# A change to a kernel

A Trainium2 kernel in raw Bass. Each change is traced through the code before it is run; then its result is given, and at the end why.

## The inputs

From the reference program:

~~~python
D_MODEL = 1024
BATCH = 1
SEQ = 512
DEPTH = 2
DEC_BATCH = 1
DEC_SEQ = 32
PAST_LEN = 256
CHUNK = 64
N_META = 16
A_HEADS = 8
A_NOPE = 64
A_ROPE = 32
A_V = 64
A_LORA = 256
ROPE_THETA = 10000.0
B_QHEADS = 8
B_KVHEADS = 2
B_G = B_QHEADS // B_KVHEADS
B_HD = 64
B_WINDOW = 128
B_WCHUNKS = B_WINDOW // CHUNK
C_HEADS = 4
C_DK = 128
C_DV = 256
C_LOWRANK = 16
C_TAU = 16.0
C_BLOCK = 16
D_FF = 4 * D_MODEL
N_BRANCH = 3
Q_BLOCK = 128
EPS = 1e-6
NEG = -1e30
SPLITS = (A_HEADS * A_NOPE, A_HEADS * A_ROPE, A_LORA, A_ROPE,
          B_QHEADS * B_HD, B_KVHEADS * B_HD, B_KVHEADS * B_HD,
          C_HEADS * C_DK, C_HEADS * C_DK, C_HEADS * C_DV, C_LOWRANK, C_HEADS * C_DV,
          N_BRANCH * D_MODEL)
D_IN = sum(SPLITS)
kernel_name = 'hybrid_mla_swa_gla_stream_step'
_drawn_inputs = setup_inputs
def setup_inputs(seed: int = 0) -> dict:
    key = jax.random.key(seed)
    ks = iter(jax.random.split(key, 32))
    def nrm(shape, scale=1.0):
        return scale * jax.random.normal(next(ks), shape, jnp.float32)
    def gain(shape):
        return 1.0 + 0.05 * jax.random.normal(next(ks), shape, jnp.float32)
    win = min(B_WINDOW, PAST_LEN)
    return {
        'x_prompt': nrm((BATCH, SEQ, D_MODEL)),
        'x_sample': nrm((DEC_BATCH, DEC_SEQ, D_MODEL)),
        'cache_A_ckv': nrm((DEPTH, DEC_BATCH, PAST_LEN, A_LORA)),
        'cache_A_krope': nrm((DEPTH, DEC_BATCH, PAST_LEN, A_ROPE)),
        'cache_A_meta_ckv': nrm((DEPTH, DEC_BATCH, N_META, A_LORA)),
        'cache_A_meta_krope': nrm((DEPTH, DEC_BATCH, N_META, A_ROPE)),
        'cache_B_k': nrm((DEPTH, DEC_BATCH, win, B_KVHEADS, B_HD)),
        'cache_B_v': nrm((DEPTH, DEC_BATCH, win, B_KVHEADS, B_HD)),
        'cache_B_meta_k': nrm((DEPTH, DEC_BATCH, N_META, B_KVHEADS, B_HD)),
        'cache_B_meta_v': nrm((DEPTH, DEC_BATCH, N_META, B_KVHEADS, B_HD)),
        'state_C': nrm((DEPTH, DEC_BATCH, C_HEADS, C_DK, C_DV), 0.5),
        'meta_tokens': nrm((N_META, D_MODEL)),
        'g_pre_mix': gain((DEPTH, D_MODEL)),
        'w_in': nrm((DEPTH, D_MODEL, D_IN), D_MODEL ** -0.5),
        'g_kv': gain((DEPTH, A_LORA)),
        'w_uk': nrm((DEPTH, A_LORA, A_HEADS, A_NOPE), A_LORA ** -0.5),
        'w_uv': nrm((DEPTH, A_LORA, A_HEADS, A_V), A_LORA ** -0.5),
        'b_sinks': nrm((DEPTH, B_QHEADS), 0.5),
        'w_alpha': nrm((DEPTH, C_LOWRANK, C_HEADS * C_DK), C_LOWRANK ** -0.5),
        'b_alpha': nrm((DEPTH, C_HEADS * C_DK), 0.1),
        'g_gla': gain((DEPTH, C_DV)),
        'w_up_a': nrm((DEPTH, A_HEADS * A_V, D_MODEL), (A_HEADS * A_V) ** -0.5),
        'w_up_b': nrm((DEPTH, B_QHEADS * B_HD, D_MODEL), (B_QHEADS * B_HD) ** -0.5),
        'w_up_c': nrm((DEPTH, C_HEADS * C_DV, D_MODEL), (C_HEADS * C_DV) ** -0.5),
        'w_out': nrm((DEPTH, D_MODEL, D_MODEL), D_MODEL ** -0.5),
        'g_post_mix': gain((DEPTH, D_MODEL)),
        'g_pre_mlp': gain((DEPTH, D_MODEL)),
        'w_ff1': nrm((DEPTH, D_MODEL, D_FF), D_MODEL ** -0.5),
        'w_ff2': nrm((DEPTH, D_FF, D_MODEL), D_FF ** -0.5),
        'g_post_mlp': gain((DEPTH, D_MODEL)),
    }
def setup_inputs(seed=0):
    import zlib
    import numpy as np
    out = dict(_drawn_inputs(seed))
    spreads = {}
    factors = {'b_sinks': 8.0}
    for name, (base, spread) in spreads.items():
        noise = np.random.default_rng([zlib.crc32(name.encode()), seed]).standard_normal(out[name].shape)
        drawn = base * np.exp(spread * noise) if base else spread * noise
        out[name] = jnp.asarray(drawn.astype(out[name].dtype))
    for name, factor in factors.items():
        out[name] = (out[name] * factor).astype(out[name].dtype)
    return out
~~~

## The kernel

This version passes the check below. Parts that the changes do not touch are left out, as marked.

~~~python
import concourse.bass as bass
from concourse import mybir
from contextlib import ExitStack
import numpy as np
F32 = mybir.dt.float32
F32R = mybir.dt.float32r
ALU = mybir.AluOpType
ACT = mybir.ActivationFunctionType
AX = mybir.AxisListType
P = 128
D = 1024
KD = D // P
SEQ, META, DEC = 512, 16, 32
T = SEQ + META + DEC
HALF = T // 2
DEPTH = 2
# ... lines 17 to 22 left out
WIN = 128
# ... lines 24 to 39 left out
def plan_units():
# ... lines 41 to 56 left out
    ff1 = [[("ff1", 8 * g + n) for n in range(8)] for g in range(4)]
    ff2 = [[("ff2", 8 * g + n) for n in range(8)] for g in range(4)]
    units += ff1[0] + ff1[1] + ff2[0] + ff1[2] + ff2[1] + ff1[3] + ff2[2] + ff2[3]
    return units
UNITS = plan_units()
NU = len(UNITS)
UIDX = {u: n for n, u in enumerate(UNITS)}
STRASSEN = range(2 * KD, 4 * KD, 2)
ADJOINED = STRASSEN[-2:]
HALF_GROUPS = range(2, 6)
LAST_TWO = (24, 28)
KINDS = UNITS + [(kind, n) for n in STRASSEN for kind in ("ff1 even", "ff1 odd", "ff1 sums")] + [
    ("ff2 two", 4 * g + d) for g in HALF_GROUPS for d in range(4)] + [("ff2 two", n) for n in LAST_TWO]
KIDX = {u: n for n, u in enumerate(KINDS)}
def run_order():
    two = {g: [KIDX["ff2 two", 4 * g + d] for d in range(4)] for g in HALF_GROUPS}
# ... lines 73 to 81 left out
    return (2, 4) if kind in ("up_a", "up_b", "ff2 two") else (1, KD)
# ... lines 83 to 99 left out
class Steps:
# ... lines 101 to 105 left out
    def done(self, engine, name=None):
        self.count[engine] += 1
        if name is not None:
            key = engine, self.layer, name
            assert key not in self.seen, key
            self.seen[key] = self.count[engine]
        return 1
    def mark(self, engine, name):
        self.seen[engine, self.layer, name] = self.count[engine]
    def at(self, engine, name, layer):
        if self.known is None:
            return 1
        return self.known[engine, layer, name]
def build(nc, io, known):
    st = Steps(known)
    ctx = ExitStack()
    with ctx:
# ... lines 123 to 126 left out
        def at(name, shape, dt, offset):
            size = 4 * int(np.prod(shape[1:]))
            assert offset + size <= 229344, (name, offset + size)
            return nc.alloc_sbuf_tensor_at(name, shape, dt, offset=offset)
# ... lines 131 to 134 left out
        row = 4 * T
# ... lines 136 to 144 left out
        work = place["next"]
        BASE, MLP, MIX, EDGE = range(0, 3), range(3, 5), range(5, 9), range(9, 13)
        SUMS = 13
# ... lines 148 to 152 left out
        def split_set(name, n, off):
            return (at(name + "_raw", [P, n, T], F32, off), at(name + "_lo", [P, n, T], F32R, off),
                    at(name + "_hi", [P, n, T], F32R, off + n * row))
        h_raw, h_lo, h_hi = split_set("h", KD, r_h)
        oc_raw, oc_lo, oc_hi = split_set("oc", KD, r_oc)
        hid0 = split_set("hid0", KD, r_oc)
        hid1 = split_set("hid1", KD, work)
# ... lines 160 to 165 stand in the diff
        s1_hi = at("s1_hi", [P, 512], F32R, r_sig + 4096)
        sums = [(by_k(s_raw[0]), by_k(s_lo[0]), by_k(s1_hi)), (by_k(s_raw[1]), by_k(s_lo[1]), h_hi[:, 0:4, HALF:HALF + 128]),
                (h_raw[:, 0:4, HALF:HALF + 128], h_lo[:, 0:4, HALF:HALF + 128], h_lo[:, 0:4, HALF + 128:HALF + 256])]
        h_free = at("h_free", [P, KD, T], F32, r_h + 8 * row)
        mix = at("mix", [P, KD, T], F32, work + 16 * row)
        facc = at("facc", [P, KD, T], F32, work + 16 * row)
        nsum = at("nsum", [P, 4, T], F32, work + 24 * row + 2 * 8192)
# ... lines 173 to 268 left out
        pe_done, act_done, dve_done, pool_done = (sem(n) for n in ("pe_done", "act_done", "dve_done", "pool_done"))
# ... lines 270 to 332 left out
        def program(block):
            H = (slice(0, HALF), slice(HALF, T))
            def A(e, n, layer=None):
                return st.at(e, n, st.layer if layer is None else layer)
# ... lines 337 to 354 left out
            def ready_names(kind, n, k):
# ... lines 356 to 364 left out
                lo = y_engine_of_lo(k) if s == "y" else "dve" if s == "oc" else "pool"
# ... lines 366 to 370 left out
            plan = []
# ... lines 372 to 433 left out
            def layer_plan(l):
# ... lines 435 to 532 left out
                for u in RUN[next(dn):]:
                    kind, n = KINDS[u]
                    if u in V_MLP:
                        continue
                    if kind == "ff1 sums":
                        plan.append((l, ("strassen", u)))
                        continue
# ... lines 540 to 547 stand in the diff
                        plan.extend([(l, ("after", v, 1)) for v in V_MLP[0:2]] + [(l, ("free",))])
                        plan.extend([(l, ("half", v, 1)) for v in V_MLP[2:]])
                if l + 1 < DEPTH:
                    lap(l, "post_mlp", "next", (l, U_MLP), (l + 1, V_NEXT))
                    plan.append((l, ("spill",)))
                else:
                    lap(l, "post_mlp", None, (l, U_MLP), (l, []))
# ... lines 555 to 579 left out
                done_at[l_, u] = now
            for l_ in range(DEPTH):
                for n in STRASSEN:
                    for kind in ("ff1 even", "ff1 odd"):
                        begun_at[l_, KIDX[kind, n]], done_at[l_, KIDX[kind, n]] = (v[l_, KIDX["ff1 sums", n]] for v in (begun_at, done_at))
            weights = [v for u in RUN for v in ([u - 2, u - 1] if KINDS[u][0] == "ff1 sums" else [u])]
            to_split = [v for u in RUN for v in ([u, u - 2, u - 1] if KINDS[u][0] == "ff1 sums" else [u])]
# ... lines 587 to 593 stand in the diff
                    if kind == "ff2" and n >= 24:
                        return [*MLP, *BASE] if u == U_MLP[0] else [*MLP, *BASE, EDGE[3]] if u in U_MLP else [*BASE]
                    return [*BASE, *MLP]
                return [*EDGE, *BASE] if u < LAP + 2 else [*BASE]
            slot_of, slot_before, free_at, last_user = {}, {}, [0.0] * len(w_at), [None] * len(w_at)
            for l_ in range(DEPTH):
                for u in weights:
# ... lines 601 to 603 left out
                    free_at[slot], last_user[slot] = done_at[l_, u], (l_, u)
            loads, loaded = {}, [0] * len(w_at)
            for key in slot_of:
                loaded[slot_of[key]] += 32 if KINDS[key[1]][0] == "ff2 two" else 16
                loads[key] = loaded[slot_of[key]]
            guard_of = {}
            for l_ in range(DEPTH):
# ... lines 611 to 617 stand in the diff
                        guard_of[l_, u] = (l_ if u > LAP + 2 else l_ - 1, KIDX["ff1 sums", STRASSEN[-1]])
            full, split = [], [(l_, u) for l_ in range(DEPTH) for u in to_split][LAP:]
            now, summed_for = 0, -1
            begun, crossing, held = False, False, False
            on_dve = {(0, u) for u in range(LAP)} | {(l_, u) for l_ in range(DEPTH) for u in range(LAP, UIDX["qr", 0])}
            for l_, step in plan:
                if step == ("strassen", KIDX["ff1 sums", ADJOINED[0]]):
                    for v in (0, -2, -1):
                        key = split.pop(0)
                        assert key == (l_, KIDX["ff1 sums", ADJOINED[1]] + v), key
                        assert v == 0 or done_at[slot_before[key]] + 2 <= now, key
                        full.append((l_, ("w", key[1])))
                full.append((l_, step))
                if step[0] == "rstd" and l_ >= 0 and step[1:] in (("post_mix", 0), ("post_mlp", 0)):
                    crossing = True
                if step[0] == "tokens" and step[2:] == (1, 2):
# ... lines 634 to 640 stand in the diff
                now += {"half": 1, "dense": 2, "pair": 2, "strassen": 3.5}.get(step[0], 0)
                if step == ("half", LAP - 1, 0) and l_ == 0:
                    begun = True
                most = {"half": 0 if step[1:] and step[1] in U_B else 1, "dense": 2 if len(step) == 2 else 0, "splits": 1, "free": 2, "pair": 0, "strassen": 4}[step[0]]
                if step[0] == "dense" and KINDS[step[1]][0] == "ff2 two":
                    most = 4
                if held:
                    most = 0
                while begun and split and most:
                    key = split[0]
                    was = slot_before.get(key)
                    g_ = guard_of.get(key)
                    if KINDS[key[1]][0] == "ff1 sums":
                        n = KINDS[key[1]][1]
                        earlier = [slot_before[key[0], key[1] - i] for i in (1, 2)]
                        if summed_for < key[0] or n == ADJOINED[1] or (n > STRASSEN[0] and done_at[key[0], KIDX["ff1 sums", n - 2]] > now):
# ... lines 657 to 662 stand in the diff
                        break
                    full.append((key[0], ("w", key[1])))
                    if crossing:
                        on_dve.add(key)
                    assert now + 2 <= begun_at[key], (key, now, begun_at[key])
                    split.pop(0)
                    most -= 1
# ... lines 670 to 673 left out
            for i, key in enumerate(halves):
                l_, u, o, hf = key
# ... lines 676 to 740 left out
            def _(sp):
                xs = io["x"].rearrange("(k p) t -> p k t", p=P)
                def load_x(hf):
                    for g in range(2):
                        sp.dma_start(x[:, 4 * g:4 * g + 4, H[hf]], xs[:, 4 * g:4 * g + 4, H[hf]]).then_inc(x_loaded[2 * hf + g], 16)
                def load(l, u):
                    slot, (kind, n) = slot_of[l, u], KINDS[u]
                    if kind == "ff2 two":
                        g, d = n // 4, n % 4
                        for o in range(2):
                            at_w = l * NU + UIDX["ff2", 8 * (g // 2) + 2 * d + o]
                            sp.dma_start(wraw[slot][:, 512 * o:512 * o + 512], io["w"][at_w][:, 512 * (g % 2):512 * (g % 2) + 512]).then_inc(w_loaded[slot], 16)
                        return
                    v = UIDX["ff1", n + (kind == "ff1 odd")] if kind.startswith("ff1 ") else u
                    sp.dma_start(wraw[slot][:, :], io["w"][l * NU + v]).then_inc(w_loaded[slot], 16)
                def spread_keys(l, first):
                    if first == 0:
                        sp.wait_ge(dve_done, A("dve", "rope k", l))
                        sp.wait_ge(a_loaded["a_kr"], 32 * (l + 1))
                    else:
                        sp.wait_ge(dve_done, A("dve", "qrot 1", l))
                        sp.wait_ge(act_done, A("act", "qraw 1", l))
                    for h in range(first, first + 4):
                        sp.dma_start(k_cat[64:128, h, :], k_rope[64:128, :]).then_inc(k_spread, 16)
                sp.dma_start(const[:, 0:CONST_FIRST], io["const"][:, 0:CONST_FIRST]).then_inc(ones_loaded, 16)
# ... lines 766 to 773 left out
                sp.dma_start(const[:, CONST_FIRST:CONST_LOADED], io["const"][:, CONST_FIRST:CONST_LOADED]).then_inc(rest_loaded, 16)
                sp.dma_start(par[:, :].rearrange("p (a n) -> p a n", a=DEPTH), io["par"].rearrange("a p n -> p a n")).then_inc(par_loaded, 16)
                sp.wait_ge(rest_loaded, 16)
                sp.dma_start(w_alpha[96:112, :], io["w_alpha"][0]).then_inc(par_loaded, 16)
                for l, u in list(slot_of)[LAP:]:
                    if slot_before[l, u] is not None:
                        pl, pu = slot_before[l, u]
                        sp.wait_ge(pe_done, A("pe", f"dense {pu}", pl))
# ... lines 782 to 787 stand in the diff
                        sp.dma_start(io["c_out"][bass.ds(l, 1)].rearrange("a (k p) n -> p (a k) n", p=P), ckv[:, :, :]).then_inc(latent_stored, 16)
                    if KINDS[u] in (("gate_c", 0), ("up_c", 0)):
                        spread_keys(l, 0 if KINDS[u][0] == "gate_c" else 4)
                    if KINDS[u] == ("gate_c", 1):
                        sp.wait_ge(dve_done, A("dve", "krot", l))
                        sp.dma_start(io["kr_out"][bass.ds(l, 1)].rearrange("a p n -> (a p) n"), kra[64:96, :]).then_inc(latent_stored, 16)
                    if KINDS[u] == ("up_c", 1):
                        sp.wait_ge(pe_done, A("pe", f"gla z {C_HEADS - 1}", l))
                        m0 = CONST["mask_s"][0]
                        sp.dma_start(const[64:64 + MIXED, m0:m0 + 320], io["const"][0:MIXED, m0:m0 + 320]).then_inc(mask_loaded, 16)
                    if KINDS[u] == ("up_c", 2):
                        sp.wait_ge(dve_done, A("dve", "prep a 13", l))
                        sp.wait_ge(pool_done, A("pool", "meta zero", l))
                        by_pair = va_48[META:2 * META, :].rearrange("p (t a n) -> p t a n", t=4, a=2)
                        for a in range(2):
                            sp.dma_start(va_meta[META * a:META * a + META, :, a, :], by_pair[:, :, a, :]).then_inc(meta_spread, 16)
                    if KINDS[u] == ("out", 0) and l + 1 < DEPTH:
                        sp.wait_ge(pe_done, A("pe", f"gla z {C_HEADS - 1}", l))
                        sp.wait_ge(dve_done, A("dve", "a shift 12", l))
                        sp.dma_start(w_alpha[96:112, :], io["w_alpha"][l + 1]).then_inc(par_loaded, 16)
                ys = io["y_out"].rearrange("(k p) t -> p k t", p=P)
                for hf in range(2):
                    for g in range(2):
                        sp.wait_ge(dve_done, A("dve", f"x post_mlp {4 * g + 3} {hf}", DEPTH - 1))
                        sp.dma_start(ys[:, 4 * g:4 * g + 4, H[hf]], x[:, 4 * g:4 * g + 4, H[hf]]).then_inc(last_stored, 16)
                sp.wait_ge(last_stored, 64)
                sp.wait_ge(latent_stored, 32 * DEPTH)
            @block.tensor
            def _(pe):
# ... lines 817 to 826 left out
                def dense_unit(u, hfs):
# ... lines 828 to 860 left out
                    for o in range(nout):
                        for hf in hfs:
                            wait_bank(u, o, hf)
                            key = (l, src, n // 8 if kind == "ff2" else 8 + n // 4 if kind == "ff2 two" else 0, hf if halved else 0)
                            fresh = key not in first_use
                            first_use.add(key)
                            for k in range(kt):
                                if fresh and halved:
                                    which, at_l = ("next", l - 1) if src == "h" else ("pre_mlp", l)
                                    pe.wait_ge(act_done, A("act", f"{which} hi {k} {hf}", at_l))
                                    pe.wait_ge(dve_done, A("dve", f"{which} lo {k} {hf}", at_l))
# ... lines 872 to 881 left out
                def strassen(u):
                    n = KINDS[u][1]
                    for v in (u - 2, u - 1):
                        pe.wait_ge(act_done, A("act", f"w hi {v}"))
                        pe.wait_ge(pool_done, A("pool", f"w lo {v}"))
# ... lines 887 to 899 left out
                    def token_sum(i):
                        if n == STRASSEN[0]:
                            pe.wait_ge(act_done, A("act", f"t hi {i}"))
                            if i == 3:
                                pe.wait_ge(pool_done, A("pool", "t lo 3"))
                            else:
                                pe.wait_ge(dve_done, A("dve", f"t lo {i}"))
# ... lines 907 to 912 left out
                    pe.wait_ge(dve_done, A("dve", f"w lo {u}"))
# ... lines 914 to 1212 left out
                def prep_b(s):
                    if s == 0:
                        pe.wait_ge(act_done, A("act", f"evac {UIDX['vb', 0]} 0 1"))
# ... lines 1216 to 1226 left out
                def b_scores(i):
                    if i > 0:
                        pe.wait_ge(dve_done, A("dve", f"b turned {i - 1} 1"))
                    else:
# ... lines 1231 to 1233 left out
                        pe.wait_ge(dve_done, A("dve", f"evac {UIDX['qb', 3]} 0 1"))
                        pe.wait_ge(b_loaded, 48 * (l + 1))
                    for g in range(B_G):
                        qc = slice(128 * i, 128 * i + 128) if i < 4 else slice(META0, T)
                        rows = P if i < 4 else MIXED
                        for n_ in range(1 if i < 4 else 2):
                            for t in range(2):
                                r64 = slice(64 * t, 64 * t + 64)
                                if i < 4:
                                    a, nk = KB_WIN[i], key_count("b", i)
                                    key = kb_win[r64, a:a + nk] if i < 3 else kb[r64, SEQ - 192:SAMP0]
                                    c0 = 208 * (g % 2)
                                else:
                                    o, key = ((0, kb_c[r64, :]), (WIN + META, kb[r64, META0:T]))[n_]
# ... lines 1248 to 1317 left out
            def _(act):
# ... lines 1319 to 1324 left out
                def w_hi(u):
                    if KINDS[u][0] == "ff1 sums":
                        for i, (raw, _, hi) in enumerate(sums):
                            act.wait_ge(dve_done, A("dve", f"sum {i} {u}"))
                            act.activation(hi, raw, ACT.Copy).then_inc(act_done, st.done("act", f"w hi {u} {i}"))
# ... lines 1330 to 1335 left out
                    act.activation(whi[slot][:, :], wraw[slot][:, :], ACT.Copy).then_inc(act_done, st.done("act", f"w hi {u}"))
                def strassen(u):
                    for i, parts in enumerate(((f"early early {u}", f"evac {u} 0 1"), (f"late late {u}", f"evac {u} 1 0"))):
                        n = KINDS[u][1] + i
                        for part in parts:
                            act.wait_ge(dve_done, A("dve", part))
                        t = hid1[0][:, n % 8, :]
                        link(act.activation(t, t, ACT.Relu))
# ... lines 1344 to 1357 stand in the diff
                def link(ins, name=None):
                    ins.then_inc(act_done, st.done("act", name))
                    act.wait_ge(act_done, st.count["act"])
                def evac(u, hfs):
                    kind, n = KINDS[u]
                    if kind.startswith("gate"):
                        if hfs[0] == 0:
# ... lines 1365 to 1385 left out
                    for hf in hfs:
# ... lines 1387 to 1411 left out
                        elif kind == "ff1":
                            g = n // 8
                            if hf == 0:
                                if g >= 2 and n % 8 == 0:
                                    act.wait_ge(pe_done, A("pe", f"dense {UIDX['ff2', 8 * (g - 2) + 7]}"))
# ... lines 1417 to 1436 left out
                def to_rstd(which, hf):
                    act.wait_ge(pe_done, A("pe", f"ms {which} {hf}"))
                    if which in ("pre_mlp", "next") and l >= 0:
                        act.wait_ge(dve_done, A("dve", f"nrm {'post_mix' if which == 'pre_mlp' else 'post_mlp'} {KD - 1} {hf}"))
# ... lines 1441 to 1461 left out
                def spill():
# ... lines 1463 to 1465 left out
                    else:
                        act.wait_ge(x_back, 16 * (l + 1))
                        act.wait_ge(dve_done, A("dve", f"x post_mlp {KD - 1} 1"))
# ... lines 1469 to 1560 left out
                def prep_a(s):
# ... lines 1562 to 1589 left out
                    if s not in ("square", "load", "load cache", 0) and prep_evac(s) == "act":
# ... lines 1591 to 1608 left out
                        else:
                            for i, (_, _, n, dst) in enumerate(VA_TILES[s - 10]):
                                act.activation(dst, ps[0:n, pair.start + i, :], ACT.Copy).then_inc(
# ... lines 1612 to 1646 left out
                for l, step in order:
# ... lines 1648 to 1674 left out
                    elif step[0] == "prep_b":
                        if step[1] == 0:
                            act.wait_ge(pe_done, A("pe", f"a values {len(jobs) - 1}"))
                            act.wait_ge(act_done, A("act", f"evac {UIDX['vb', 0]} 0 1"))
                            meta = vb[:, META0:SAMP0].rearrange("p (a n) -> p a n", a=1).to_broadcast([P, 3, META])
                            act.activation(vb_keys[:, :, CHUNK:CHUNK + META], meta, ACT.Copy).then_inc(act_done, st.done("act"))
                            late = vb[:, 128:384].rearrange("p (a n) -> p a n", a=2)[:, :, CHUNK:128]
                            act.activation(vb_keys[:, 1:3, 0:CHUNK], late, ACT.Copy).then_inc(act_done, st.done("act", "b keys"))
                            for dst, name in ((kb_c, "b_k"), (vb_c, "b_v")):
                                act.dma_start(dst[:, :], io[name][bass.ds(l, 1)].rearrange("a p n -> (a p) n")).then_inc(b_loaded, 16)
                            act.wait_ge(dve_done, A("dve", f"evac {UIDX['kb', 0]} 0 1"))
                            for i, n in ((0, 128), (1, 192), (2, 192)):
                                first = max(128 * i - CHUNK, 0)
                                act.activation(kb_win[:, KB_WIN[i]:KB_WIN[i] + n], kb[:, first:first + n], ACT.Copy).then_inc(act_done, st.done("act"))
# ... lines 1689 to 1698 left out
                        if step[1] == 1:
                            act.wait_ge(pe_done, A("pe", "b vtok"))
                            act.activation(v_own[:, :, :].rearrange("p a n -> p (a n)"), ps[:, T0, :], ACT.Copy).then_inc(act_done, st.done("act", "b vtok"))
# ... lines 1702 to 1707 left out
                    elif step[0] == "split_y":
# ... lines 1709 to 1711 left out
                        if step[1] == KD - 2:
                            act.wait_ge(pool_done, A("pool", "y lo 5"))
                            act.wait_ge(dve_done, A("dve", f"y lo {KD - 1}"))
# ... lines 1715 to 1719 left out
            def _(dve):
                def link(ins, name=None):
                    ins.then_inc(dve_done, st.done("dve", name))
                    dve.wait_ge(dve_done, st.count["dve"])
                def w_lo(u):
                    slot = slot_of[l, u]
                    dve.wait_ge(act_done, A("act", f"w hi {u}"))
                    dve.tensor_tensor(wlo[slot][:, :], wraw[slot][:, :], whi[slot][:, :].bitcast(F32), ALU.subtract
                                      ).then_inc(dve_done, st.done("dve", f"w lo {u}"))
                def weight_sums(u):
                    n = KINDS[u][1]
                    even, odd = (wraw[slot_of[l, v]] for v in (u - 2, u - 1))
                    for v in (u - 2, u - 1):
                        dve.wait_ge(w_loaded[slot_of[l, v]], loads[l, v])
                    if n > STRASSEN[0]:
                        dve.wait_ge(pe_done, A("pe", f"half {KIDX['ff1 sums', n - 2]} 0 1"))
                    a11, a12, a21, a22 = (t[:, first:first + 512] for t in (even, odd) for first in (0, 512))
                    link(dve.tensor_tensor(s_raw[0][:, :], a21, a22, ALU.add), f"sum 0 {u}")
                    link(dve.tensor_tensor(s_raw[1][:, :], s_raw[0][:, :], a11, ALU.subtract), f"sum 1 {u}")
                    dve.tensor_tensor(sums[2][0], by_k(a12), sums[1][0], ALU.subtract).then_inc(dve_done, st.done("dve", f"sum 2 {u}"))
                    dve.tensor_tensor(a21, a11, a21, ALU.subtract).then_inc(dve_done, st.done("dve", f"s3 {u}"))
                def sum_lows(u):
                    for i, (raw, lo, hi) in enumerate(sums):
# ... lines 1743 to 1749 stand in the diff
                        dve.wait_ge(act_done, A("act", f"t hi {j}"))
# ... lines 1751 to 1769 stand in the diff
                    kept = {i: h_free[:, j:j + 2, HALF + 128:HALF + 268] for j, i in ((0, 5), (2, 6))}
                    low, mid, top = (bank(u, *at_) for at_ in ((0, 0), (0, 1), (1, 0)))
                    even, odd = hid1[0][:, n % 8, :], hid1[0][:, n % 8 + 1, :]
                    by_two = lambda t: t.rearrange("p (a n) -> p a n", a=2)
                    def keep(i, src):
                        dve.wait_ge(pe_done, A("pe", f"product {i} {u}"))
                        dve.tensor_copy(kept[i], by_two(src)).then_inc(dve_done, st.done("dve", f"kept {i} {u}"))
                    def add_kept(i, src, dst, after, name):
                        dve.wait_ge(pe_done, A("pe", after))
                        dve.wait_ge(dve_done, A("dve", f"kept {i} {u}"))
                        dve.tensor_tensor(by_two(dst), kept[i], by_two(src), ALU.add).then_inc(dve_done, st.done("dve", name))
                    dve.wait_ge(pe_done, A("pe", f"dense {KIDX['ff2 two', 4 * (n // 4 - 2) + 3]}"))
# ... lines 1782 to 1784 left out
                    dve.tensor_tensor(even[:, H[0]], even[:, H[0]], top, ALU.add).then_inc(dve_done, st.done("dve", f"early early {u}"))
# ... lines 1786 to 1793 left out
                    dve.tensor_tensor(odd[:, H[0]], odd[:, H[0]], top, ALU.add).then_inc(dve_done, st.done("dve", f"evac {u} 1 0"))
                    if n == ADJOINED[0]:
                        sum_lows(KIDX["ff1 sums", ADJOINED[1]])
                def add_square(u, hf, o=0):
# ... lines 1798 to 1802 left out
                    if n >= 1:
                        total = nsum[:, 0, H[hf]]
                        dve.tensor_tensor(total, total, nsum[:, 2, H[i % 2]], ALU.add).then_inc(dve_done, st.done("dve", f"sum {which} {n} {hf}"))
# ... lines 1806 to 1811 left out
                def add_later(u, hf, o=0):
                    add_waiting()
                    waiting.append((u, hf, o))
                def evac(u, outs, hfs):
# ... lines 1816 to 1821 left out
                    for o in (range(outs_of(kind)[0]) if outs is None else outs):
                        for hf in hfs:
# ... lines 1824 to 1869 left out
                            elif kind in ("up_a", "up_b"):
                                dve.wait_ge(act_done, A("act", f"sig {UIDX['gate_' + kind[-1], n + o]} {hf}"))
# ... lines 1872 to 1878 left out
                            elif kind == "ff2":
                                g, m = n // 8, n % 8
                                if g == 0:
                                    if m == 0 and hf == 0:
                                        dve.wait_ge(dve_done, A("dve", f"x post_mix {KD - 1} 1"))
                                    ins = dve.tensor_copy(facc[:, m, c], src)
                                else:
                                    if hf == 0:
                                        dve.wait_ge(dve_done, A("dve", f"evac {KIDX['ff2 two', 4 * HALF_GROUPS[-1] + m // 2]} {m % 2} 1"))
# ... lines 1888 to 1897 left out
                def add_square_x(which, j, hf):
# ... lines 1899 to 1901 left out
                    if j >= 1:
                        total = nsum[:, 1, :]
                        dve.tensor_tensor(total, total, nsum[:, square_at(j), :], ALU.add).then_inc(dve_done, st.done("dve", f"sum {which} {j} {hf}"))
# ... lines 1905 to 1908 left out
                def norm(which, hf, j):
                    src = norm_src[which]
                    pre = None if which == "post_mlp" and l + 1 == DEPTH else "pre_mlp" if which == "post_mix" else "next"
                    if j == 0:
                        add_waiting()
                        dve.wait_ge(act_done, A("act", f"rstd {which} {hf}"))
                        if which == "post_mix":
                            dve.wait_ge(x_back, 16 * (l + 1))
                            dve.wait_ge(act_done, A("act", f"evac {UIDX['out', KD - 1]} 0 {hf}"))
                        else:
                            dve.wait_ge(dve_done, A("dve", f"evac {UIDX['ff2', 31]} 0 {hf}"))
                    for k in (2 * j, 2 * j + 1):
                        t = src[:, k, H[hf]]
                        dve.scalar_tensor_tensor(t, t, p_("g_" + which, k), rstd[:, H[hf]], ALU.mult, ALU.mult
                                                 ).then_inc(dve_done, st.done("dve", f"nrm {which} {k} {hf}"))
                    if pre and j >= 1:
                        add_square_x(pre, j - 1, hf)
                    two = slice(2 * j, 2 * j + 2)
# ... lines 1927 to 1929 left out
                def tokens(which, hf, part):
# ... lines 1931 to 1938 left out
                    def lo(k, n):
# ... lines 1940 to 1961 left out
                def gla(h, s):
# ... lines 1963 to 1972 left out
                    if s.startswith("v lev"):
# ... lines 1974 to 1978 left out
                        for m in PAIR[i]:
                            keys, tail, late = level_parts(m)
                            two = keys.rearrange("p (b g c t) -> p b g c t", b=2, c=2, t=m)
# ... lines 1982 to 2083 left out
                def rotate(cosx, raw, pair, rows, name):
                    two = lambda ap: ap.rearrange("p (a n) -> p a n", a=2)
# ... lines 2086 to 2273 left out
                for at_step, (l, step) in enumerate(order):
# ... lines 2275 to 2320 left out
                    elif step[0] == "split_y":
                        for k in (step[1], step[1] + 1):
                            if y_engine_of_lo(k) == "dve":
                                dve.wait_ge(act_done, A("act", f"y hi {k}"))
                                dve.tensor_tensor(oc_lo[:, k, :], y[:, k, :], oc_hi[:, k, :].bitcast(F32), ALU.subtract
                                                  ).then_inc(dve_done, st.done("dve", f"y lo {k}"))
            @block.gpsimd
            def _(pool):
                def link(ins, name=None):
                    ins.then_inc(pool_done, st.done("pool", name))
                    pool.wait_ge(pool_done, st.count["pool"])
                def w_lo(u):
# ... lines 2333 to 2339 left out
                    pool.tensor_tensor(wlo[slot][:, :], wraw[slot][:, :], whi[slot][:, :].bitcast(F32), ALU.subtract
                                       ).then_inc(pool_done, st.done("pool", f"w lo {u}"))
                def lo_tile(lo, raw, hi, name, hname):
                    pool.wait_ge(act_done, A("act", hname))
                    pool.tensor_tensor(lo, raw, hi.bitcast(F32), ALU.subtract).then_inc(pool_done, st.done("pool", name))
# ... lines 2345 to 2377 left out
                def gla(h, s):
                    bc = bcum[h % 2]
                    if s == "v decay" and h == 0:
                        pool.wait_ge(dve_done, A("dve", f"evac {UIDX['kralr', 0]} 0 1"))
# ... lines 2382 to 2388 left out
                    if s.startswith("v arg"):
# ... lines 2390 to 2393 left out
                        for m in PAIR[i]:
                            keys, tail, late = level_parts(m)
                            two = keys.rearrange("p (b g c t) -> p b g c t", b=2, c=2, t=m)
# ... lines 2397 to 2403 left out
                            if m <= 16:
# ... lines 2405 to 2408 left out
                                pool.tensor_tensor(e_first, ref, b_first, ALU.subtract).then_inc(pool_done, st.done("pool"))
                                pool.tensor_tensor(e_late, b_late, ref, ALU.subtract).then_inc(pool_done, st.done("pool"))
# ... lines 2411 to 2455 left out
                def b(i, what):
# ... lines 2457 to 2463 left out
                    if what == "low":
                        lo_tile(ob_lo[:, :, BLOCKS[i]], ob_raw[:, :, BLOCKS[i]], ob_hi[:, :, BLOCKS[i]], f"ob lo {i}", f"ob hi {i}")
                for l, step in order:
                    st.layer = l
                    if step[0] in ("dense", "half", "after"):
                        evac(step[1], (0, 1) if step[0] == "dense" else (step[2],))
                    elif step[0] == "w" and (l, step[1]) not in on_dve:
# ... lines 2471 to 2481 stand in the diff
                        for n in range(KINDS[step[1]][1], KINDS[step[1]][1] + 2):
                            lo_tile(hid1[1][:, n % 8, :], hid1[0][:, n % 8, :], hid1[2][:, n % 8, :], f"hid lo {n}", f"hid hi {n}")
                    elif step[0] == "masks":
                        level_masks()
                    elif step[0] == "gla":
                        gla(step[1], step[2])
                    elif step == ("prep_a", "load"):
# ... lines 2489 to 2570 left out
def pack_units(i, l):
# ... lines 2572 to 2574 left out
    part = {n: w_in[:, edge[j]:edge[j + 1]] for j, n in enumerate(
# ... lines 2576 to 2579 left out
    for u, (kind, n) in enumerate(UNITS):
# ... lines 2581 to 2590 left out
        elif kind in ("up_a", "up_b"):
# ... lines 2592 to 2617 left out
def kernel(**inputs):
# ... lines 2619 to 2621 left out
    two = range(DEPTH)
# ... lines 2623 to 2661 left out
~~~

## The check

Each version is built for the chip and then run in the instruction-level simulator with its race detector on. The run must end, and the outputs must be finite and agree with the reference within bounds. A version can fail by a data race, a semaphore race, a deadlock, NaN or inf, wrong values, a read of memory that it has not written, or a refusal by the build. The simulator fills memory that was never written with NaN and refuses most reads of bytes that still belong to an earlier tile.

## Change 1, to the kernel above

~~~diff
--- before.py
+++ after.py
@@ -160,6 +160,8 @@
         hid = [hid0, hid1]
         t_sets = [(at(f"t{i}_raw", [P, 4, HALF], F32, r_oc + 4 * row * i), at(f"t{i}_lo", [P, 4, HALF], F32R, r_oc + 4 * row * i),
                    at(f"t{i}_hi", [P, 4, HALF], F32R, r_oc + 4 * row * i + 2 * row)) for i in range(4)]
+        t_raw = {0: at("t0_early", [P, 4, HALF], F32, work + 24 * row + 2 * 8192), 1: t_sets[1][0],
+                 2: at("t2_early", [P, 4, HALF], F32, work + 26 * row + 2 * 8192), 3: t_sets[3][0]}
         by_k = lambda t: t.rearrange("p (k m) -> p k m", k=4)
         s_raw = [at(f"s{i + 1}_raw", [P, 512], F32, r_sig + 2048 * i) for i in range(2)]
         s_lo = [at(f"s{i + 1}_lo", [P, 512], F32R, r_sig + 2048 * i) for i in range(2)]
@@ -540,8 +542,10 @@
                     plan.append((l, ("half" if u in U_MIX + U_MLP else "dense", u) + ((0,) if u in U_MIX + U_MLP else ())))
                     if kind == "up_b":
                         plan.append((l, ("split_y", n)))
-                    if (kind, n) == ("ff2", 7) or (kind == "ff2 two" and n in range(8, 12)):
-                        plan.append((l, ("token sums", 0 if kind == "ff2" else n - 7)))
+                    if kind == "ff2" and n in (0, 1, 2, 3, 4, 5, 7):
+                        plan.append((l, ("token sums", min(n, 6))))
+                    if kind == "ff2 two" and n in range(8, 11):
+                        plan.append((l, ("token sums", n - 1)))
                     if u == U_MIX[-1]:
                         lap(l, "post_mix", "pre_mlp", (l, U_MIX), (l, V_MLP))
                         plan.append((l, ("pair", V_MLP[0:2], 1, None)))
@@ -587,7 +591,7 @@
             def slots_for(l, u):
                 kind, n = KINDS[u]
                 if kind.startswith("ff1 ") or kind == "ff2 two":
-                    return [*BASE] if (kind, n) in (("ff2 two", 22), ("ff2 two", 23)) else [*MLP, SUMS] if n == ADJOINED[0] and kind != "ff2 two" else [*BASE, *MLP, SUMS]
+                    return [*BASE, *MLP] if kind == "ff2 two" and n < 12 else [*BASE, *MLP, SUMS]
                 if kind in ("out", "ff1", "ff2"):
                     if kind == "out" or (kind == "ff1" and n < 8):
                         return [*MLP, *MIX] if u in U_MIX else [*BASE, *MIX] if u in V_MLP else [*BASE] if kind == "out" else [*BASE, *MLP]
@@ -611,7 +615,7 @@
                 for u in weights:
                     kind, n = KINDS[u]
                     if slot_of[l_, u] == SUMS:
-                        guard_of[l_, u] = (l_, UIDX["ff1", KD - 1])
+                        guard_of[l_, u] = (l_, KIDX["ff2 two", 8])
                     if kind in ("out", "ff1") and slot_of[l_, u] in [*MLP, *MIX]:
                         guard_of[l_, u] = (l_, UIDX["up_b", 6])
                     if slot_of[l_, u] in EDGE and (l_ > 0 or u > LAP + 2):
@@ -634,7 +638,7 @@
                     crossing = False
                 if step[0] in ("hold", "free"):
                     held = step[0] == "hold"
-                if step == ("token sums", 1):
+                if step == ("token sums", 6):
                     summed_for = l_
                 if step[0] not in ("half", "dense", "splits", "pair", "free", "strassen"):
                     continue
@@ -657,6 +661,7 @@
                             break
                         was = max(earlier, key=lambda c: done_at.get(c, 0))
                         was = was if was in done_at else None
+                        g_ = next((guard_of[key[0], key[1] - i] for i in (1, 2) if (key[0], key[1] - i) in guard_of), None)
                     if crossing and begun_at[key] - now > 5:
                         break
                     if (was is not None and done_at[was] + (1 if step[0] == "splits" else 2) > now) or (g_ is not None and done_at[g_] + 2 > now):
@@ -782,6 +787,8 @@
                     if (l, u) in guard_of:
                         gl, gu = guard_of[l, u]
                         sp.wait_ge(pe_done, A("pe", f"dense {gu}", gl))
+                    if slot_of[l, u] == SUMS:
+                        sp.wait_ge(dve_done, A("dve", "t lo 2", l))
                     load(l, u)
                     if KINDS[u] == ("cv", 4):
                         sp.wait_ge(dve_done, A("dve", "c 1", l))
@@ -1344,14 +1351,14 @@
                         act.activation(t, t, ACT.Square).then_inc(act_done, st.done("act", f"hid {n}"))
                         round_tile(hid1[2][:, n % 8, :], t, (act_done, A("act", f"hid {n}")), f"hid hi {n}")
                 def token_sums(i):
-                    if i == 3:
-                        return
-                    j = (0, 2, 1, None, 3)[i]
-                    if j == 3:
-                        act.wait_ge(pool_done, A("pool", "t raw 3"))
-                    else:
-                        act.wait_ge(dve_done, A("dve", f"t raw {j}"))
-                    act.activation(t_sets[j][2][:, :, :], t_sets[j][0][:, :, :], ACT.Copy).then_inc(act_done, st.done("act", f"t hi {j}"))
+                    if i == 6:
+                        act.wait_ge(pe_done, A("pe", f"dense {UIDX['ff2', KD - 1]}"))
+                    for j in {6: (0, 2), 7: (1,), 9: (3,)}.get(i, ()):
+                        if j == 3:
+                            act.wait_ge(pool_done, A("pool", "t raw 3"))
+                        else:
+                            act.wait_ge(dve_done, A("dve", f"t raw {j}"))
+                        act.activation(t_sets[j][2][:, :, :], t_raw[j][:, :, :], ACT.Copy).then_inc(act_done, st.done("act", f"t hi {j}"))
                 def round_tile(dst, src, wait, name):
                     act.wait_ge(*wait)
                     act.activation(dst, src, ACT.Copy).then_inc(act_done, st.done("act", name))
@@ -1743,7 +1750,7 @@
                         dve.wait_ge(act_done, A("act", f"w hi {u} {i}"))
                         dve.tensor_tensor(lo, raw, hi.bitcast(F32), ALU.subtract).then_inc(dve_done, st.done("dve", f"w lo {u}" if i == 2 else None))
                 def token_sums(i):
-                    raw = [t[0][:, :, :] for t in t_sets]
+                    raw = {j: t[:, :, :] for j, t in t_raw.items()}
                     def part(t, i, j):
                         return t[:, 4 * i:4 * i + 4, H[j]].bitcast(F32)
                     def low(j):
@@ -1751,19 +1758,24 @@
                         dve.tensor_tensor(t_sets[j][1][:, :, :], raw[j], t_sets[j][2][:, :, :].bitcast(F32), ALU.subtract
                                           ).then_inc(dve_done, st.done("dve", f"t lo {j}"))
                     if i == 0:
+                        dve.wait_ge(pe_done, A("pe", f"dense {UIDX['ff1', KD - 1]}"))
+                    if i < 6:
+                        j, a, b = ((0, (0, 1), (0, 0)), (2, (1, 1), (0, 1)))[i // 3]
+                        if i % 3 == 0:
+                            link(dve.tensor_tensor(raw[j], part(h_hi, *a), part(h_hi, *b), ALU.subtract))
+                        elif i % 3 == 1:
+                            link(dve.tensor_tensor(raw[j], raw[j], part(h_lo, *a), ALU.add))
+                        else:
+                            link(dve.tensor_tensor(raw[j], raw[j], part(h_lo, *b), ALU.subtract), f"t raw {j}")
+                    if i == 6:
                         dve.wait_ge(pe_done, A("pe", f"dense {UIDX['ff2', KD - 1]}"))
-                    if i in (0, 1):
-                        j, a, b = ((0, (0, 1), (0, 0)), (2, (1, 1), (0, 1)))[i]
-                        link(dve.tensor_tensor(raw[j], part(h_hi, *a), part(h_hi, *b), ALU.subtract))
-                        link(dve.tensor_tensor(raw[j], raw[j], part(h_lo, *a), ALU.add))
-                        link(dve.tensor_tensor(raw[j], raw[j], part(h_lo, *b), ALU.subtract), f"t raw {j}")
-                    if i == 2:
                         link(dve.tensor_tensor(raw[1], part(h_hi, 1, 1), raw[0], ALU.subtract))
                         link(dve.tensor_tensor(raw[1], raw[1], part(h_lo, 1, 1), ALU.add), "t raw 1")
-                    if i == 3:
-                        dve.wait_ge(pool_done, A("pool", "t raw 3"))
+                    if i == 7:
                         low(0)
                         low(2)
+                    if i == 8:
+                        dve.wait_ge(pool_done, A("pool", "t raw 3"))
                         low(1)
                 def strassen(u):
                     n = KINDS[u][1]
@@ -2471,11 +2483,11 @@
                         w_lo(step[1])
                     elif step[0] == "token sums":
                         raw, lo, hi = (t[:, :, :] for t in t_sets[3])
-                        if step[1] == 2:
+                        if step[1] == 7:
                             pool.wait_ge(dve_done, A("dve", "t raw 1"))
                             link(pool.tensor_tensor(raw, h_hi[:, 4:8, H[0]].bitcast(F32), t_sets[1][0][:, :, :], ALU.subtract))
                             pool.tensor_tensor(raw, raw, h_lo[:, 4:8, H[0]].bitcast(F32), ALU.add).then_inc(pool_done, st.done("pool", "t raw 3"))
-                        if step[1] == 4:
+                        if step[1] == 9:
                             pool.wait_ge(act_done, A("act", "t hi 3"))
                             pool.tensor_tensor(lo, raw, hi.bitcast(F32), ALU.subtract).then_inc(pool_done, st.done("pool", "t lo 3"))
                     elif step[0] == "strassen":
~~~

### Trace

1. The diff, hunk by hunk.
- Adds `t0_early` and `t2_early` at `work + 24 * row + 2 * 8192` and `work + 26 * row + 2 * 8192`, and the dict `t_raw`.
- Plan: token sums become ten steps, 0 to 6 behind `ff2` 0..5 and 7, and 7 to 9 behind `ff2 two` 8..10.
- `slots_for`: `ff2 two` below 12 gets BASE and MLP; every other `ff1 ...` or `ff2 two` kind gets BASE, MLP and SUMS.
- The SUMS guard moves from `ff1` 7 to `ff2 two` 8.
- `summed_for` is set at step 6.
- A "ff1 sums" key inherits a guard through `g_`.
- SP adds a wait on `t lo 2` before each SUMS load.
- ACT, DVE and Pool renumber and split their token sums.

2. Space and aliasing. `row` = 4·560 = 2240 bytes. A `[P, 4, HALF]` fp32 tile is 4·280·4 = 4480 bytes, or two rows. `t0_early` covers rows 24–26 and `t2_early` rows 26–28, both past 16384 bytes. `nsum` has shape `[P, 4, T]`, four rows from the same start. The two tiles cover `nsum` exactly, with no growth and no overlap of each other. They clear `hid1` (16 rows from `work`) and `facc` (rows 16–24).

3. Can `nsum` still be in use when `t0_early` is first written? Step 0 on DVE begins with `dve.wait_ge(pe_done, A("pe", f"dense {UIDX['ff1', KD - 1]}"))`. The `pre_mlp` mean-square matmuls feed the rstd that produces `h`, and `ff1` 7 consumes `h`. Matmuls complete in program order per the Trainium skill (TensorE: Matmul & The Clock Gate), so that count means the PE reads of `nsum` are over. The DVE adds into it came before them. The next use is for post_mlp, far behind. Closed.

4. Is `h` complete for step 0? `part(h_hi, 0, 1)` and its low parts were written by ACT and DVE. PE waits on `pre_mlp hi k hf` and `lo k hf` for fresh halves before `ff1`, and both halves precede `ff1` 7. The DVE wait carries that order.

5. DVE arithmetic by hand. `i` = 0: `j` = 0, raw0 = hi(0,1) − hi(0,0). `i` = 1: plus lo(0,1). `i` = 2: minus lo(0,0), named `t raw 0`. `i` = 3, 4, 5 give (1,1) − (0,1) in raw2, named `t raw 2`. These are the old three operations. Each goes through `link`, so the same-engine read after write has its semaphore wait. Step 6 forms raw1 = hi(1,1) − raw0 + lo(1,1), after linked writes of raw0. Operands are SBUF fp32 with matching shapes.

6. Who still reads `hid0` when `t_sets` at `r_oc` is written? Steps 0–5 write only the early tiles. Step 6 on DVE waits for `ff2` 7 before writing raw1 into `t_sets[1][0]`. ACT at step 6 has its own wait for `ff2` 7 before `t hi 0` and `t hi 2`. Pool writes raw3 at step 7 after `t raw 1`, itself after `ff2` 7. `low(0)` and `low(2)` at step 7 follow the DVE wait. The removed DVE wait is restored in step 6.

7. Does every producer precede its consumer? ACT: 6 → (0, 2), 7 → (1,), 9 → (3,). `.get(i, ())` idles elsewhere. `low(1)` overwrites raw1 in place; step 8 waits for `t raw 3` (Pool's reader of raw1) and `low` waits for `t hi 1` (ACT's reader). Pool's `t lo 3` at step 9 waits for `t hi 3`. The plan emits 7, 8 and 9 after `ff2 two` 8, 9 and 10. All names PE waits on (`t hi 0..3`, `t lo 0..3`) exist once per layer, before the first strassen, which needs `ff2 two` 11: 4·(16//4−2)+3 = 11.

8. Weight sums write into `h`: `sums[2]` uses `h_raw[:, 0:4, HALF:HALF + 128]`. Are the token sums done with k 0..3 of half 1? They are read in DVE steps 0–2 and 3–5. Step 6 reads `h(1,1)`, which is k 4..7, and Pool reads k 4..7 of half 0. `summed_for` is set at step 6, so `weight_sums` stands after it in DVE order, and the DVE wait on `ff2` 7 shows that PE has left the `ff1` reads. Closed.

9. The SUMS slot. Its address is left out; it may cover the early tiles. The last readers of raw0 and raw2 are ACT `t hi 0`/`t hi 2`, DVE `t raw 1`, and `low(0)`, `low(2)`. `t lo 2` is the last of these in DVE order, and each low waits for its ACT copy. SP waits for `t lo 2` of the same layer before every SUMS load, so a DMA cannot land early. Pool never reads raw0 or raw2.

10. Could SP's new wait deadlock? SP is in order, so loads behind the first SUMS load stall until `ff2 two` 8 and step 7 are over. `ff2 two` 8..11 cannot use SUMS and precede it in the weight order. The first candidate is `ff1 even` 16. Step 7 needs only ACT step 6 plus earlier work. Could ACT or DVE meet the split of 16 first? The sums key takes `g_` from its even or odd weight, and the test `done_at[g_] + 2 > now` holds it until `ff2 two` 9 has been planned, past step 7. Budget 4 then admits sums, even and odd, with `ff2 two` 10 and 11 (4 units) before strassen 16, which meets `now + 2 <= begun_at`.

11. The adjoined assertion. Strassen 28 needs `ff2 two` 23. With six slots chosen by earliest release (selection lines left out), a tail such as two 20, two 21, 26 (two slots), two 22, two 23, 28 (two), 30 (two) gives 28 the slots of 20 and 21, and 30 those of 26. Two dense steps, 4 units, separate 26 from 28, so `done_at[...] + 2 <= now` holds. The exact RUN is left out, so this is not proof.

12. At the end of a layer, can `nsum` writes meet a SUMS reader, now that `ff2 two` 22 and 23 may sit there? The lap's squares follow evacuations of later `ff2` units, whose PE counts lie behind all those matmuls. The next layer's SUMS load waits again on that layer's `ff2 two` 8 and `t lo 2`.

13. Weighing: no fault is found. The riskiest new access is the SP load into SUMS over the early raws, closed by `sp.wait_ge(dve_done, A("dve", "t lo 2", l))`. The remaining exposure is a build-time schedule assertion resting on omitted slot selection. The forecast is a pass.

Verdict before the run: it passes the check (chance of passing: 82 in 100).

### Result

The version passed the check. It also gave the right result on a Trainium2 chip.

## Why change 1 passed

A near version failed with a data race:

~~~text
RaceCondition: Single-core race (core 0)
WRITE(t1_lo_107) without proper synchronization with prior op READ(t1_raw_106) which is Pool instruction #356, but this WRITE is only synchronized with Pool instructions through #353.
Prior Instruction I-28170 :  PL TensorTensor wait:S[dve_done]>=933 out=[dt.float32@t3_raw_112_set:[[1120, 128], [1, 1120]]] in=[dt.float32@h_hi_93_set+2240:[[4480, 128], [560, 4], [1, 280]], dt.float32@t1_raw_106_set:[[1120, 128], [1, 1120]]] op=AluOpType.subtract  update:S[pool_done]++1
[cut]
~~~

From that version to this one:

~~~diff
--- before.py
+++ after.py
@@ -1776,4 +1776,5 @@
                         low(2)
                     if i == 8:
+                        dve.wait_ge(pool_done, A("pool", "t raw 3"))
                         low(1)
                 def strassen(u):
~~~

The easiest place to break is the low part of t1. `t1_raw` and `t1_lo` share one address, since both are placed at `r_oc + 4 * row * i`, so `low(1)` on DVE overwrites raw1 in place. Pool reads raw1 at step 7, in the first subtraction that forms raw3. `low` itself waits only for ACT's `t hi 1`, which says nothing about Pool.

In this version step 8 first runs `dve.wait_ge(pool_done, A("pool", "t raw 3"))`. That count is raised by Pool's second raw3 operation. The first goes through `link`, so Pool waits for its completion before the second, and the awaited count covers the read.

The near version lacks only that line. Its message names exactly this pair: the write of `t1_lo_107` against Pool #356, which reads `t1_raw_106` and writes `t3_raw_112`, while DVE was synchronized only through Pool #353. The kernel before the change had the same wait, in its step 3.

The rule, that engines have separate streams and order only through semaphores, is in the Trainium skill's architecture page; the message applies it.

The moved early tiles hold too. The `ff1` 7 wait guards their first write over `nsum`. Should the SUMS slot cover them, SP's wait on `t lo 2` guards the later load.

The trace in hindsight. The forecast was right. Step 7 decided it: it names Pool as the reader of raw1 and the `t raw 3` wait before the in-place write, the very pair of the near version's message. Recounted: 4·4·280 = 4480 bytes for each early tile, two of them equal the 8960 bytes of `nsum`, and 4·(16//4−2)+3 = 11.

Step 9 could not place the SUMS slot, whose address is left out. Step 11 guessed at the unit order and the slot selection, and step 12 leaned on lap lines not printed. The pass settles that the build's schedule assertions hold and that the checker finds no race there; the exact slots stay unknown.

To carry over. When a staged computation is renumbered and a tile's low part overwrites its raw part in place, list every engine that reads the raw tile and find, before the overwrite, a wait on each one's completion.
